# A change to a kernel

A Trainium2 kernel in raw Bass. Each change is traced through the code before it is run; then its result is given, and at the end why.

## The inputs

From the reference program:

~~~python
D_MODEL = 1024
BATCH = 1
SEQ = 512
DEPTH = 2
N_MIXERS = 2
N_CONV = (DEPTH + 1) // 2
N_ATTN = DEPTH // 2
CONV_WIDTH = 31
N_HEADS = 16
HEAD_DIM = D_MODEL // N_HEADS
BLOCK_Q = 128
PEER_HEADS = 8
PEER_DQ = 256
PEER_DQH = PEER_DQ // 2
N_KEYS = 128
N_EXPERTS = N_KEYS * N_KEYS
PEER_TOPK = 16
PEER_CHUNK = 128
ADA_CHUNKS = 6
EPS = 1e-6
kernel_name = 'hybrid_conv_stickbreak_peer_adaln'
_drawn_inputs = setup_inputs
def setup_inputs(seed: int = 0) -> dict:
    key = jax.random.key(seed)
    ks = jax.random.split(key, 24)
    D = D_MODEL
    n = jax.random.normal
    f = jnp.float32
    inv = D ** -0.5
    return {
        'x': n(ks[0], (BATCH, SEQ, D), f),
        'c': n(ks[1], (BATCH, D), f),
        'ada_w': n(ks[2], (DEPTH, D, ADA_CHUNKS * D), f) * (0.5 * inv),
        'ada_b': n(ks[3], (DEPTH, ADA_CHUNKS * D), f) * 0.01,
        'norm_mix_g': 1.0 + 0.02 * n(ks[4], (DEPTH, D), f),
        'norm_ffn_g': 1.0 + 0.02 * n(ks[5], (DEPTH, D), f),
        'cv_w_in': n(ks[6], (N_CONV, D, 2 * D), f) * inv,
        'cv_b_in': n(ks[7], (N_CONV, 2 * D), f) * 0.01,
        'cv_w_dw': n(ks[8], (N_CONV, CONV_WIDTH, D), f) * CONV_WIDTH ** -0.5,
        'cv_b_dw': n(ks[9], (N_CONV, D), f) * 0.01,
        'cv_ln_g': 1.0 + 0.02 * n(ks[10], (N_CONV, D), f),
        'cv_ln_b': n(ks[11], (N_CONV, D), f) * 0.01,
        'cv_w_out': n(ks[12], (N_CONV, D, D), f) * inv,
        'cv_b_out': n(ks[13], (N_CONV, D), f) * 0.01,
        'sb_w_qkv': n(ks[14], (N_ATTN, D, 3 * N_HEADS * HEAD_DIM), f) * inv,
        'sb_w_o': n(ks[15], (N_ATTN, N_HEADS * HEAD_DIM, D), f) * (N_HEADS * HEAD_DIM) ** -0.5,
        'pk_w_q': n(ks[16], (DEPTH, D, PEER_HEADS * PEER_DQ), f) * inv,
        'pk_keys': n(ks[17], (DEPTH, PEER_HEADS, 2, N_KEYS, PEER_DQH), f) * PEER_DQH ** -0.5,
        'pk_u': n(ks[18], (DEPTH, N_EXPERTS, D), f) * inv,
        'pk_v': n(ks[19], (DEPTH, N_EXPERTS, D), f),
        'final_g': 1.0 + 0.02 * n(ks[20], (D,), f),
    }
def setup_inputs(seed=0):
    import zlib
    import numpy as np
    out = dict(_drawn_inputs(seed))
    spreads = {}
    factors = {'norm_mix_g': 2.736,
     'cv_b_in': 4.221,
     'cv_b_dw': 3.205,
     'cv_ln_g': 2.922,
     'cv_ln_b': 4.126,
     'cv_b_out': 3.014,
     'final_g': 2.939}
    for name, (base, spread) in spreads.items():
        noise = np.random.default_rng([zlib.crc32(name.encode()), seed]).standard_normal(out[name].shape)
        drawn = base * np.exp(spread * noise) if base else spread * noise
        out[name] = __import__('jax').numpy.asarray(drawn.astype(out[name].dtype))
    for name, factor in factors.items():
        out[name] = (out[name] * factor).astype(out[name].dtype)
    return out
~~~

## The kernel

This version passes the check below. Parts that the changes do not touch are left out, as marked.

~~~python
from contextlib import ExitStack, contextmanager
import concourse.bass as bass
from concourse import mybir
F32 = mybir.dt.float32
I32 = mybir.dt.int32
U32 = mybir.dt.uint32
ALU = mybir.AluOpType
ACT = mybir.ActivationFunctionType
AX = mybir.AxisListType
P = 128
D = 1024
SEQ = 512
DEPTH = 2
KB = D // P
TILES = SEQ // P
HALF = 2 * P
WIDTH = 31
HEADS = 16
HD = D // HEADS
PAIRS = HEADS // 2
PH = 8
NK = 128
TOPK = 16
PICKS = PH * TOPK
EPS = 1e-6
# ... lines 26 to 42 stand in the diff
                  ("b_dw", KB), ("ln_g", KB), ("ln_b", KB)):
    COLS[_name] = (_at, _n)
    _at += _n
N_COLS = _at
ADA_CHUNKS = 6 * D // NC
ASIDE = 6
ADA_PIECES = ((0, 4), (4, 4), (8, 2), (10, 2), (12, 12))
QKV = [kind * 4 + j for j in range(4) for kind in range(3)]
CHAIN = ([("ada", 0, 0, range(ADA_CHUNKS - ASIDE)),
# ... lines 52 to 56 left out
CHUNKS = [(_s, _l, 0 if _s == "ada" else _h, _i) for _s, _l, _h, _k in CHAIN for _i in _k]
NUMBER = {_c: _n for _n, _c in enumerate(CHUNKS)}
# ... lines 59 to 61 left out
class Steps:
    def __init__(self, engine, sem, met):
        self.engine, self.sem, self.met, self.count, self.static = engine, sem, met, 0, 0
    def apart(self):
        self.engine.sem_inc(self.met, 1)
    def __call__(self, instruction):
        instruction.then_inc(self.sem, 1)
        self.count = self.count + 1
        self.static += 1
        self.engine.wait_ge(self.sem, self.count)
    def behind(self, instruction):
        instruction.then_inc(self.sem, 1)
        self.engine.wait_ge(self.sem, self.count)
        self.count = self.count + 1
        self.static += 1
    def free(self, instruction):
        instruction.then_inc(self.sem, 1)
        self.count = self.count + 1
        self.static += 1
    def settle(self):
        self.engine.wait_ge(self.sem, self.count)
    @contextmanager
    def loop(self, times, per):
        base, static = self.count, self.static
        with self.engine.Fori(0, times) as i:
            self.count = i * per + base
# ... lines 88 to 94 stand in the diff
            return ctx.enter_context(nc.sbuf_tensor(name, shape, dt))
        def ps(name):
            return ctx.enter_context(nc.psum_tensor(name, [P, 512], F32))
        def sem(name):
            return ctx.enter_context(nc.semaphore(name))
        x = sb("x", [P, TILES, D])
# ... lines 101 to 108 stand in the diff
        scratch = sb("scratch", [P, 3 * D])
        region = sb("region", [P, (SPARE + ROUND) * HALF])
        cols = sb("cols", [P, N_COLS])
        mod_cols = sb("mod_cols", [P, 4, KB])
        c_act = sb("c_act", [P, KB])
# ... lines 114 to 123 left out
        eps_col = sb("eps_col", [P, 1])
        sumsq = sb("sumsq", [P, 2, 2])
        root = sb("root", [P, 2, 2])
        rstd = sb("rstd", [P, 2, 2])
        iota_keys = sb("iota_keys", [P, NK])
# ... lines 129 to 135 stand in the diff
        top_i = sb("top_i", [P, 2, 2, TOPK], U32)
        top_f = sb("top_f", [P, 2, 2, TOPK])
        best_i = sb("best_i", [P, 2, TOPK], U32)
        place_i = sb("place_i", [P, 2, 2, TOPK], U32)
        place_f = sb("place_f", [P, 2, 2, TOPK])
# ... lines 141 to 145 left out
        xn = scratch[:, 0:D]
        qs = scratch[:, D:2 * D].rearrange("p (s n) -> p s n", s=2)
        y_tmps = scratch[:, 2 * D:3 * D].rearrange("p (c n) -> p c n", c=2)
        y_tmp = scratch[:, 2 * D + 512:3 * D]
        hot2 = scratch[:, 0:2 * GROUP * NK].rearrange("p (s t n) -> p s t n", s=2, t=GROUP)
        hot1 = scratch[:, 2 * GROUP * NK:2 * GROUP * (NK + ROUND)].rearrange("p (s t n) -> p s t n", s=2, t=GROUP)
# ... lines 152 to 163 stand in the diff
        q_t = region[:, 8192:10240].rearrange("p (k t) -> p k t", k=KB)
        beta = region[:, 10240:12288].rearrange("p (e t n) -> p e t n", e=2, t=2)
        a_t = region[:, 12288:14336].rearrange("p (e j q) -> p e j q", e=2, q=HALF)
        stay = region[:, 14336:16384].rearrange("p (e t n) -> p e t n", e=2, t=2)
        PAST = WIDTH - 1
        LONG = PAST + SEQ
        u_t = region[:, 0:KB * LONG].rearrange("p (k t) -> p k t", k=KB)
        c_ts = [region[:, 4336 + i * 2048:6384 + i * 2048].rearrange("p (k t) -> p k t", k=KB) for i in range(2)]
        ln_rstd = region[:, 8432:8688]
        b_out_row = region[0:1, 8704:9728]
        c_sq = region[:, 12800:14848].rearrange("p (k t) -> p k t", k=KB)
# ... lines 175 to 181 stand in the diff
        acc = [ps("acc0"), ps("acc1")]
        mid = [ps("mid0"), ps("mid1")]
        mean, var = out_e[1][:, 0:HALF], out_e[2][:, 0:HALF]
        def col(name, i=None, n=1):
            at, size = COLS[name]
            return cols[:, at:at + size] if i is None else cols[:, i + at:i + at + n]
        cols_in, x_in, b_out_in, g_ffn_in, final_in, keys_in = map(
            sem, ("cols_in", "x_in", "b_out_in", "g_ffn_in", "final_in", "keys_in"))
        consts_ready = sem("consts_ready")
        weights_in = [sem(f"weights_in{i}") for i in range(2)]
        bias_in = sem("bias_in")
        aside_in = [sem(f"aside_in{i}") for i in range(ASIDE)]
        aside_used = sem("aside_used")
        acc_full, acc_free, ada_used = sem("acc_full"), sem("acc_free"), sem("ada_used")
        c_silu_ready, c_pad_ready, ada_taken, ada_ready, cols_full, rows_full, mod_ready, rows_ready, rows_done = map(
            sem, ("c_silu_ready", "c_pad_ready", "ada_taken", "ada_ready", "cols_full", "rows_full", "mod_ready",
                  "rows_ready", "rows_done"))
        root_ready, rstd_ready, xn_ready, xn_t_full, h_t_ready, h_rows_ready = map(
            sem, ("root_ready", "rstd_ready", "xn_ready", "xn_t_full", "h_t_ready", "h_rows_ready"))
        conv_ready, mean_full, centred, squared, var_full, dev_ready, normed, silu_ready = map(
            sem, ("conv_ready", "mean_full", "centred", "squared", "var_full", "dev_ready", "normed", "silu_ready"))
        scores_full, scores_ready = map(sem, ("scores_full", "scores_ready"))
# ... lines 204 to 214 stand in the diff
            sem, ("picks_t_full", "picks_t_ready", "hots_ready", "gates_full", "gates_ready"))
        e_dots_full, e_gelu_ready, e_act_ready, vtab_used, e_out_full = map(
            sem, ("e_dots_full", "e_gelu_ready", "e_act_ready", "vtab_used", "e_out_full"))
        act_steps, dve_steps, pool_steps = sem("act_steps"), sem("dve_steps"), sem("pool_steps")
# ... lines 219 to 225 stand in the diff
            return CREDIT + IN_ACC[stage, l, h, i] + 1
        def half_no(l, h):
            return 2 * l + h
        def norm_no(l, h, which, tt):
            return ((l * 2 + which) * 2 + h) * 2 + tt
        N_NORMS = 4 * 2 * DEPTH
        PK = {(l, h): half_no(l, h) * 8 for l in range(DEPTH) for h in range(2)}
        quarters = [slice(0, KB // 2), slice(KB // 2, KB)]
# ... lines 234 to 239 stand in the diff
            src = {("ada", 0): a["ada0"], ("ada", 1): a["ada1"], ("glu", 0): a["w_in"], ("out", 0): a["w_out"],
                   ("pk", 0): a["pk0"], ("qkv", 1): a["w_qkv"], ("out", 1): a["w_o"], ("pk", 1): a["pk1"]}
            def load(n):
                stage, l, h, i = CHUNKS[n]
                if (stage, l, h) == ("qkv", 1, 0) and i in QKV[:2]:
                    sp.wait_ge(vtab_used, l * NK - 1 + n % 2)
                elif n >= 2:
                    before = CHUNKS[n - 2]
                    if before[0] == "ada":
                        sp.wait_ge(ada_used, OF_ADA[before] + 1)
                    else:
                        sp.wait_ge(acc_full, IN_ACC[before] + 1)
                sp.dma_start(weights[:, n % 2, :], src[stage, l][i, :, :]).then_inc(weights_in[n % 2], 16)
            def tables(l):
                def u_in_(i, s):
# ... lines 255 to 261 stand in the diff
                    else:
                        sp.wait_ge(acc_full, len(IN_ACC) - 1 + s)
                    u_in_(s, s)
                    v_in_(s, s)
                sp.wait_ge(e_dots_full, dense_no(l, 0) + 1)
                u_in_(2, 0)
                def pair(i, more):
                    for s in range(2):
                        n = i * 2 + s + dense_no(l, 0)
                        if s == 0 or more:
                            sp.wait_ge(e_dots_full, n)
                            u_in_(i * 2 + (s + 1), 1 - s)
                        sp.wait_ge(vtab_used, n - 1)
# ... lines 275 to 278 left out
            for n in range(len(CHUNKS)):
                load(n)
                at = CHUNKS[n]
                if at == ("ada", 0, 0, 1):
                    sp.dma_start(ada_bias[:, :], a["ada_b"][0, :].rearrange("(i n) -> i n", n=NC)).then_inc(bias_in, 16)
                    sp.dma_start(x[:, :, :], a["x"].rearrange("(t p) d -> p t d", p=P)).then_inc(x_in, 16)
                    sp.dma_start(b_out_row, a["b_out"].rearrange("(o n) -> o n", o=1)).then_inc(b_out_in, 16)
                    sp.dma_start(g_ffn_row, a["g_ffn"][0, :].partition_broadcast(P)).then_inc(g_ffn_in, 16)
                if at[:3] == ("ada", 0, 0) and at[3] % 2 == 1 and at[3] // 2 < ASIDE:
                    i = at[3] // 2
                    sp.dma_start(aside[i], a["ada0"][ADA_CHUNKS - ASIDE + i, :, :]).then_inc(aside_in[i], 16)
                if at == ("glu", 0, 0, 1):
                    sp.wait_ge(aside_used, 1)
                    sp.dma_start(sub_keys, a["keys0"]).then_inc(keys_in, 16)
                if at == ("ada", 1, 0, 1):
                    sp.wait_ge(ada_ready, 1)
                    sp.dma_start(ada_bias[:, :], a["ada_b"][1, :].rearrange("(i n) -> i n", n=NC)).then_inc(bias_in, 16)
                if at == CHUNKS[NUMBER["qkv", 1, 0, QKV[0]] - 1]:
                    tables(0)
                if at == ("qkv", 1, 0, QKV[1]):
# ... lines 299 to 305 stand in the diff
            sp.dma_start(final_row, a["final_g"].partition_broadcast(P)).then_inc(final_in, 16)
            for t in range(TILES):
                sp.wait_ge(out_ready, t + 1)
                sp.dma_start(out[t * P:(t + 1) * P, :], x[:, t, :]).then_inc(stored, 16)
            sp.wait_ge(stored, 16 * TILES)
        @block.gpsimd
        def _(pool):
# ... lines 313 to 323 left out
                                 allow_small_or_imprecise_dtypes=True))
            steps(nc.gpsimd.memset(ones_mean[:, :], 1.0 / D))
            steps(nc.gpsimd.memset(zero_row[:, :], 0.0))
            steps(nc.gpsimd.memset(ones_row[:, :], 1.0))
# ... lines 328 to 373 stand in the diff
            pe.sem_inc(scores_ready, CREDIT)
            pe.sem_inc(gates_ready, CREDIT)
            pe.wait_ge(consts_ready, 1)
            def chunk_in(stage, l, h, i):
# ... lines 378 to 380 left out
                return weights[:, n % 2, :], acc[m % 2]
            def by_token(stage, l, h, i, lhs, bias=None):
                w, to = chunk_in(stage, l, h, i)
                for tt in range(2):
                    if bias is not None:
# ... lines 386 to 418 left out
            def ada(l, first, count):
                if l and first == 0:
                    pe.wait_ge(rows_ready, 8 * l)
                for n in range(first, first + count):
                    at = NUMBER["ada", l, 0, n]
                    pe.wait_ge(weights_in[at % 2], 16 * (at // 2 + 1))
                    ada_chunk(l, n, weights[:, at % 2, :]).then_inc(ada_used, 1)
# ... lines 426 to 431 left out
            def spread_rows(l):
                if l:
                    pe.wait_ge(x_dense, l)
                    pe.wait_ge(x_gather, l)
# ... lines 436 to 463 left out
            def score(l, h, i):
# ... lines 465 to 467 left out
                for tt in range(2):
                    for c in range(2):
                        at = tt * 2 * NK + c * NK
                        last = nc.tensor.matmul(mid[i % 2][:, at:at + NK], qs[:, i % 2, c * HALF + tt * P:c * HALF + (tt + 1) * P],
                                                sub_keys[:, i * (2 * NK) + c * NK:i * (2 * NK) + (c + 1) * NK], start=True, stop=True)
                last.then_inc(scores_full, 1)
# ... lines 474 to 488 left out
            def first_attention():
# ... lines 490 to 520 left out
                pe.wait_ge(rows_done, DEPTH)
# ... lines 522 to 531 left out
            def second_attention():
# ... lines 533 to 544 left out
                for head in range(HEADS):
# ... lines 546 to 559 left out
                    blocks = keys_seen(1) // P
# ... lines 561 to 569 left out
            def peer(l):
                pe.wait_ge(picks_ready, 4 * l + 4)
                pe.wait_ge(mod_ready, 2)
                for m in range(3):
                    for tt in range(2):
                        src = pick_key[:, tt, m, :] if m < 2 else pick_gate[:, 0, tt, :]
                        at = m * HALF + tt * P
# ... lines 577 to 582 left out
                def gates_group(i, s):
                    n = i * 2 + (l * ROUNDS * GROUPS + s)
                    pe.wait_ge(hots_ready, n + 1)
                    pe.wait_ge(gates_ready, n + 1)
# ... lines 587 to 589 left out
                    last.then_inc(gates_full, 1)
                def u_block(pair, s):
                    pe.wait_ge(utab_in[s], pair * 16 + (dense_no(l, 0) // 2 + 1) * 16)
                    n = pair * 2 + (dense_no(l, 0) + s)
                    if type(n) is not int or n >= 2:
                        pe.wait_ge(e_gelu_ready, n - 1)
# ... lines 596 to 598 left out
                    last.then_inc(e_dots_full, 1)
                def v_block(pair, s):
                    pe.wait_ge(vtab_in[s], pair * 16 + (dense_no(l, 0) // 2 + 1) * 16)
                    pe.wait_ge(e_act_ready, pair * 2 + (dense_no(l, 0) + s + 1))
# ... lines 603 to 685 left out
        def _(act):
# ... lines 687 to 690 left out
            def roots(h, t):
                for tt in range(2):
                    steps(nc.scalar.activation(xn[:, :], x[:, t + tt, :], ACT.Square, accum_out=sumsq[:, h, tt:tt + 1]))
                nc.scalar.activation(root[:, h, :], sumsq[:, h, :], ACT.Sqrt, scale=1.0 / D, bias=eps_col[:, :]).then_inc(root_ready, 1)
            def scaled(h, tt):
                nc.scalar.activation(xn[:, :], x[:, 2 * h + tt, :], ACT.Copy, scale=rstd[:, h, tt:tt + 1]).then_inc(xn_ready, 1)
            def squares(l, h, which):
# ... lines 698 to 701 left out
                else:
                    act.wait_ge(*((x_gather, l) if h else (x_dense, l)))
# ... lines 704 to 720 left out
            def spread_rows(l):
                rows = [g1_row, sh2_row, sc2_row, g2_row]
# ... lines 723 to 732 left out
            def square_dev(h):
                for n, blocks in enumerate(quarters):
                    act.wait_ge(centred, 2 * h + n + 1)
                    nc.scalar.activation(c_sq[:, blocks, :], c_ts[h][:, blocks, :], ACT.Square).then_inc(squared, 1)
# ... lines 737 to 745 left out
            def take(h, j, kind):
# ... lines 747 to 752 left out
                nc.scalar.activation(to, two, ACT.Copy).then_inc(acc_free, 1)
            def first_attention():
                def sigmoids(head):
                    e = head % 2
                    for tt in range(2):
                        n = (tt + 1) * P
                        act.wait_ge(z_full, 2 * head + 2)
                        for to, sign in ((stay, -1), (beta, 1)):
                            last = nc.scalar.activation(to[:, e, tt, 0:n], out_e[2 * e][:, tt * P:tt * P + n], ACT.Sigmoid,
                                                        scale=sign * HD ** -0.5)
# ... lines 763 to 771 left out
                def head_out(head):
                    p, e = head // 2, head % 2
                    act.wait_ge(o_full, head + 1)
                    nc.scalar.activation(q_t[e * HD:(e + 1) * HD, p:p + 1, :],
                                         mid[e][e * HD:(e + 1) * HD, 0:HALF].unsqueeze(1), ACT.Copy).then_inc(o_ready, 1)
# ... lines 777 to 786 left out
            def second_attention():
# ... lines 788 to 794 left out
                def head_out(head, p, e, more):
                    if more:
                        sigmoids(head + 1, 1 - e)
                    for tt in range(2):
                        n = (2 + tt + 1) * P
                        act.wait_ge(a_t_full, (head + HEADS) * 2 + (tt + 1))
                        nc.scalar.activation(a_t[:, e, 0:n // P, tt * P:(tt + 1) * P],
                                             acc[tt][:, 0:n].rearrange("p (j q) -> p j q", q=P), ACT.Copy).then_inc(a_t_ready, 1)
                    act.wait_ge(o_full, head + (HEADS + 1))
                    nc.scalar.activation(q_t[e * HD:(e + 1) * HD, bass.ds(p, 1), :],
                                         mid[e][e * HD:(e + 1) * HD, 0:HALF].unsqueeze(1), ACT.Copy).then_inc(o_ready, 1)
# ... lines 806 to 811 left out
            def take_q(l, h, i):
                act.wait_ge(acc_full, full("pk", l, h, i))
                nc.scalar.activation(qs[:, i % 2, :], acc[IN_ACC["pk", l, h, i] % 2][:, :], ACT.Copy).then_inc(acc_free, 1)
            def take_scores(l, h, i):
                act.wait_ge(scores_full, PK[l, h] + i + 1)
                nc.scalar.activation(scores[h][:, :, i * (2 * NK):(i + 1) * (2 * NK)],
                                     mid[i % 2][:, :].rearrange("p (t n) -> p t n", t=2), ACT.Copy).then_inc(scores_ready, 1)
# ... lines 819 to 824 left out
                        between[i]()
                take_scores(l, h, PH - 1)
            def exps(l, h):
                for tt in range(2):
# ... lines 829 to 871 stand in the diff
            squares(0, 0, 0)
            squares(0, 1, 0)
            ada(0)
            norm(0, 0, 0)
# ... lines 876 to 917 left out
            for t in range(TILES):
                h = t // 2
                if t % 2 == 0:
                    act.wait_ge(*((x_gather, DEPTH) if h else (x_dense, DEPTH)))
# ... lines 922 to 928 left out
        def _(dve):
            steps = Steps(dve, dve_steps, dve_waits_met)
            tt_op, ts_op = nc.vector.tensor_tensor, nc.vector.tensor_scalar
            stt_op = nc.vector.scalar_tensor_tensor
# ... lines 933 to 937 left out
            def spread_columns(l):
                dve.wait_ge(ada_taken, l + 1)
                dve.wait_ge(bias_in, 16 * (l + 1))
                tt_op(ada_rows[:, :], ada_rows[:, :], ada_bias[:, :], ALU.add).then_inc(ada_ready, 1)
# ... lines 942 to 946 left out
                at = l * KB
                steps(stt_op(out=mod_cols[:, 1, :], in0=mod_cols[:, 1, :], scalar=1.0, in1=col("g_mix", at, KB),
                             op0=ALU.add, op1=ALU.mult))
                stt_op(out=mod_cols[:, 3, :], in0=mod_cols[:, 3, :], scalar=1.0, in1=col("g_ffn", at, KB),
                       op0=ALU.add, op1=ALU.mult).then_inc(mod_ready, 1)
            def scale_row(l):
                dve.wait_ge(rows_ready, 8 * (l + 1))
                dve.wait_ge(g_ffn_in, 16 * (l + 1))
                stt_op(out=sc2_row, in0=sc2_row, scalar=1.0, in1=g_ffn_row, op0=ALU.add, op1=ALU.mult).then_inc(rows_done, 1)
                dve.wait_ge(rows_done, l + 1)
            def gather_rows(l, tt):
                dve.wait_ge(xn_ready, norm_no(l, 1, 1, tt) + 1)
                steps(tt_op(h_rows[:, tt, :], xn[:, :], sc2_row, ALU.mult))
                tt_op(h_rows[:, tt, :], h_rows[:, tt, :], sh2_row, ALU.add).then_inc(h_rows_ready, 1)
            def residual(l, h, i):
                m = IN_ACC["out", l, h, i]
                dve.wait_ge(acc_full, full("out", l, h, i))
                at = slice(i * NC, (i + 1) * NC)
                both = y_tmp[:, :].rearrange("p (t n) -> p t n", t=2)
# ... lines 966 to 968 left out
                tt_op(to, to, both, ALU.add).then_inc(acc_free, 1)
                dve.wait_ge(acc_free, free("out", l, h, i))
            def conv(h, i, taps):
# ... lines 972 to 986 left out
                if taps[-1] == WIDTH - 1:
                    dve.sem_inc(conv_ready, 1)
# ... lines 989 to 1000 left out
            def attention(h):
                def head_weights(head, e):
# ... lines 1003 to 1012 left out
                    for tt, n in enumerate(keys):
                        if tt:
                            steps.settle()
                        tt_op(beta[:, e, tt, 0:n - 1], beta[:, e, tt, 0:n - 1], stay[:, e, tt, 1:n], ALU.mult).then_inc(a_ready, 1)
# ... lines 1017 to 1019 left out
            def rank(l, h, head):
# ... lines 1021 to 1028 left out
                def both(step, *at):
                    for tt in range(2):
                        steps.behind(step(tt, *at))
# ... lines 1032 to 1035 left out
                def list_(tt, c):
                    at = head * (2 * NK) + c * NK
                    return scores[h][:, tt, at:at + NK]
                dve.wait_ge(scores_ready, PK[l, h] + head + 1 + CREDIT)
# ... lines 1040 to 1070 left out
            def less_best(h):
                steps.settle()
                for tt in range(2):
                    gates = pick_gate[:, h, tt, :].rearrange("p (h k) -> p h k", h=PH)
                    steps(nc.vector.tensor_copy(gate_max[:, h, tt, :].unsqueeze(2), gates[:, :, 0:1]))
                    tt_op(gates, gates, gate_max[:, h, tt, :].unsqueeze(2).to_broadcast([P, PH, TOPK]), ALU.subtract
                          ).then_inc(best_ready, 1)
            def softmax(l, h):
                for tt in range(2):
                    gates = pick_gate[:, h, tt, :].rearrange("p (h k) -> p h k", h=PH)
                    dve.wait_ge(exp_ready, 2 * half_no(l, h) + tt + 1)
                    steps(nc.vector.tensor_reduce(gate_sum[:, h, tt, :], gates, axis=AX.X, op=ALU.add))
# ... lines 1083 to 1115 stand in the diff
                                pick_t[:, 0, tokens].unsqueeze(2).to_broadcast(wide), ALU.is_equal))
# ... lines 1117 to 1157 stand in the diff
                        for tt in range(2):
                            for c in range(2):
                                steps.behind(tt_op(y_tmps[:, c, :], out_e[2 * tt + c][:, :], g2_row[:, c * 512:(c + 1) * 512], ALU.mult))
                            for c in range(2):
                                half = slice(c * 512, (c + 1) * 512)
                                steps.behind(tt_op(x[:, tt, half], x[:, tt, half], y_tmps[:, c, :], ALU.add))
                        steps.settle()
                        dve.sem_inc(x_dense, 1)
                    for c in range(2):
                        add_gather(g, c)
                dve.sem_inc(x_gather, 1)
            dve.wait_ge(c_silu_ready, 1)
            steps(nc.vector.memset(c_pad[:, :, :], 0.0))
            nc.vector.tensor_copy(c_pad[:, :, ADA_CHUNKS - 1:ADA_CHUNKS], c_act[:, :].unsqueeze(2)).then_inc(c_pad_ready, 1)
# ... lines 1172 to 1242 left out
            for t in range(TILES):
# ... lines 1244 to 1247 left out
                tt_op(x[:, t, :], xn[:, :], final_row, ALU.mult).then_inc(out_ready, 1)
def kernel(**inputs):
    import numpy as np
    import concourse.bacc as bacc
    from concourse.bass_utils import run_bass_kernel_spmd
    a = {k: np.asarray(v) for k, v in inputs.items()}
    def chunked(w):
        n = w.shape[1]
        return np.ascontiguousarray(w.reshape(KB, P, n // NC, NC).transpose(2, 1, 0, 3)).reshape(n // NC, P, CHUNK)
    def column(v):
        return v.reshape(-1, P).T
    w_in = a["cv_w_in"][0].reshape(D, 2, KB, P).transpose(0, 2, 1, 3).reshape(D, 2 * D)
    arrays = {
# ... lines 1261 to 1267 stand in the diff
                                column(a["cv_b_dw"][0]), column(a["cv_ln_g"][0]), column(a["cv_ln_b"][0])], axis=1),
    }
    arrays["u_t"] = a["pk_u"].reshape(DEPTH * NK, NK, KB, P).transpose(0, 3, 2, 1).reshape(DEPTH * NK, P, D)
    for l in range(DEPTH):
        arrays[f"ada{l}"] = chunked(a["ada_w"][l])
        arrays[f"pk{l}"] = chunked(a["pk_w_q"][l])
        arrays[f"keys{l}"] = a["pk_keys"][l].transpose(3, 0, 1, 2).reshape(P, PH * 2 * NK)
    nc = bacc.Bacc("TRN2", target_bir_lowering=False, num_devices=1)
    feeds, aps = {}, {}
    for name, array in arrays.items():
        array = np.ascontiguousarray(array)
# ... lines 1279 to 1284 left out
~~~

## The check

Each version is built for the chip and then run in the instruction-level simulator with its race detector on. The run must end, and the outputs must be finite and agree with the reference within bounds. A version can fail by a data race, a semaphore race, a deadlock, NaN or inf, wrong values, a read of memory that it has not written, or a refusal by the build. The simulator fills memory that was never written with NaN and refuses most reads of bytes that still belong to an earlier tile.

## Change 1, to the kernel above

~~~diff
--- before.py
+++ after.py
@@ -26,17 +26,15 @@
 LOWEST = -3.0e38
 NC = 256
 CHUNK = KB * NC
-UR = 8
-VR = 4
-BATCH = 8
-BATCHES = PICKS // BATCH
+SLOTS = 6
+BODY = 12
+LIST = 12
 ROUNDS = 2
 ROUND = NK // ROUNDS
 GROUP = 8
 GROUPS = HALF // GROUP
 SPARE = 2
 QUAD = 4
-PER_BATCH = NK // (2 * BATCHES)
 COLS = {}
 _at = 0
 for _name, _n in (("c", KB), ("g_mix", DEPTH * KB), ("g_ffn", DEPTH * KB), ("b_in", 2 * KB), ("w_dw", KB * WIDTH),
@@ -88,7 +86,7 @@
             yield i
             assert self.static - static == per, (self.static - static, per)
         self.count, self.static = base + times * per, static + times * per
-assert GROUP * ROUND <= 512 and BATCHES % 2 == 0 and SPARE * QUAD == GROUP and QUAD * ROUND == HALF
+assert GROUP * ROUND <= 512 and SPARE * QUAD == GROUP and QUAD * ROUND == HALF
 def build(nc, a, out):
     with ExitStack() as ctx:
         def sb(name, shape, dt=F32):
@@ -101,8 +99,7 @@
         mod_rows = sb("mod_rows", [P, 3 * D])
         g1_row, sh2_row, sc2_row = (mod_rows[:, i * D:(i + 1) * D] for i in range(3))
         g2_row = sb("g2_row", [P, D])
-        u_rows = sb("u_rows", [P, UR, D])
-        v_rows = sb("v_rows", [P, VR, D])
+        rows = sb("rows", [P, SLOTS, 2 * D])
         weights = sb("weights", [P, 2, CHUNK])
         h_rows = sb("h_rows", [P, 2, D])
         h_t = sb("h_t", [P, KB, HALF])
@@ -129,7 +126,7 @@
         pick_idx = sb("pick_idx", [P, 2, PICKS], I32)
         pick_gate = sb("pick_gate", [P, 2, 2, PICKS])
         pick_key = sb("pick_key", [P, 2, 2, PICKS])
-        idx_now = sb("idx_now", [P, 2, 2, BATCH], I32)
+        idx_now = sb("idx_now", [P, 2, LIST], I32)
         dots = sb("dots", [P, PICKS])
         acts = sb("acts", [P, PICKS])
         top = sb("top", [P, 2, 2, TOPK])
@@ -152,12 +149,10 @@
         y = mod_rows[:, 0:D]
         pick_t = mod_rows[:, D:D + 3 * HALF].rearrange("p (m t) -> p m t", m=3)
         e_act = mod_rows[:, 2 * D:2 * D + 2 * HALF].rearrange("p (s t) -> p s t", s=2)
-        aside = ([u_rows[:, i:i + 2, :].rearrange("p r n -> p (r n)") for i in range(0, UR, 2)] +
-                 [v_rows[:, i:i + 2, :].rearrange("p r n -> p (r n)") for i in range(0, VR, 2)])[:ASIDE]
-        sub_keys = u_rows[:, 0:2, :].rearrange("p r n -> p (r n)")
-        scores = [u_rows[:, 2:6, :].rearrange("p r n -> p (r n)").rearrange("p (t n) -> p t n", t=2),
-                  v_rows[:, 0:4, :].rearrange("p r n -> p (r n)").rearrange("p (t n) -> p t n", t=2)]
-        h_w = u_rows[:, 6:8, :].rearrange("p r n -> p (r n)").rearrange("p (k t) -> p k t", k=KB)
+        aside = [rows[:, i, :] for i in range(ASIDE)]
+        sub_keys = rows[:, 0, :]
+        scores = [rows[:, i:i + 2, :] for i in (1, 3)]
+        h_w = rows[:, 5, :].rearrange("p (k t) -> p k t", k=KB)
         columns_of = [h_t, h_w]
         keys_t = region[:, 0:4096].rearrange("p (k t) -> p k t", k=KB)
         values = region[:, 4096:8192].rearrange("p (t n) -> p t n", t=TILES)
@@ -175,7 +170,7 @@
         g_ffn_row = region[:, 15360:16384]
         final_row = region[:, 0:1024]
         rank_room = [[r[:, tt * 1024:(tt + 1) * 1024] for tt in range(2)]
-                     for r in (region[:, 10240:12288], u_rows[:, 2:4, :].rearrange("p r n -> p (r n)"))]
+                     for r in (region[:, 10240:12288], rows[:, 1, :])]
         gates_0 = region[:, SPARE * HALF:].rearrange("p (i t) -> p i t", t=HALF)
         gates_1 = region[:, 0:ROUND * HALF].rearrange("p (q i r) -> p q i r", i=ROUND, r=QUAD)
         out_e = [ps(f"out_e{i}") for i in range(4)]
@@ -204,11 +199,8 @@
         best_ready, exp_ready, picks_ready = map(sem, ("best_ready", "exp_ready", "picks_ready"))
         z_full, sigs_ready, a_ready, a_t_full, a_t_ready, o_full, o_ready = map(
             sem, ("z_full", "sigs_ready", "a_ready", "a_t_full", "a_t_ready", "o_full", "o_ready"))
-        u_in = [sem(f"u_in{i}") for i in range(UR)]
-        v_in = [sem(f"v_in{i}") for i in range(VR)]
-        u_used, v_used = sem("u_used"), sem("v_used")
-        dots_ready, gelu_ready, acts_ready, x_dense, x_gather = map(
-            sem, ("dots_ready", "gelu_ready", "acts_ready", "x_dense", "x_gather"))
+        row_in = [sem(f"row_in{i}") for i in range(SLOTS)]
+        dotted, row_used, acts_ready, x_dense, x_gather = map(sem, ("dotted", "row_used", "acts_ready", "x_dense", "x_gather"))
         utab_in = [sem(f"utab_in{i}") for i in range(2)]
         vtab_in = [sem(f"vtab_in{i}") for i in range(2)]
         picks_t_full, picks_t_ready, hots_ready, gates_full, gates_ready = map(
@@ -219,7 +211,6 @@
         pool_waits_met, dve_waits_met = sem("pool_waits_met"), sem("dve_waits_met")
         out_ready, stored = sem("out_ready"), sem("stored")
         CREDIT = 2
-        U_CREDIT, V_CREDIT = BATCH, BATCH
         def full(stage, l, h, i):
             return IN_ACC[stage, l, h, i] + 1
         def free(stage, l, h, i):
@@ -234,6 +225,10 @@
         block = ctx.enter_context(nc.Block())
         def dense_no(l, g, i=0):
             return (l * ROUNDS + g) * ROUND + i
+        ALL_PICKS = 2 * PICKS
+        LOOPS = ROUND // BODY
+        def landed(l, k, r):
+            return k * 16 + 16 * (1 + l * (ALL_PICKS // SLOTS + (r < ALL_PICKS % SLOTS)))
         @block.sync
         def _(sp):
             sp.dma_start(cols[:, :], a["cols"]).then_inc(cols_in, 16)
@@ -255,7 +250,7 @@
                     sp.dma_start(weights[:, s, 0:D], a["u_t"][bass.ds(i + l * NK, 1), :, :].rearrange("a p n -> p (a n)")
                                  ).then_inc(utab_in[s], 16)
                 def v_in_(i, s):
-                    sp.dma_start(weights[:, s, D:2 * D], a["pk_v"][bass.ds((i + l * NK) * NK, NK), :]).then_inc(vtab_in[s], 16)
+                    sp.dma_start(weights[:, s, D:2 * D], a["uv"][bass.ds((i + l * NK) * NK, NK), D:2 * D]).then_inc(vtab_in[s], 16)
                 for s in range(2):
                     if l == 0:
                         sp.wait_ge(ada_used, len(OF_ADA) - 1 + s)
@@ -299,7 +294,7 @@
                     sp.wait_ge(e_act_ready, NK)
                     sp.dma_start(g_ffn_row, a["g_ffn"][1, :].partition_broadcast(P)).then_inc(g_ffn_in, 16)
                 if at == ("qkv", 1, 0, QKV[5]):
-                    sp.wait_ge(u_used, 2 * PICKS + U_CREDIT)
+                    sp.wait_ge(row_used, ALL_PICKS)
                     sp.dma_start(sub_keys, a["keys1"]).then_inc(keys_in, 16)
             tables(1)
             sp.wait_ge(e_act_ready, DEPTH * NK)
@@ -328,46 +323,35 @@
             steps(nc.gpsimd.iota(iota_keys[:, :], pattern=[[1, NK]], base=0, channel_multiplier=0,
                                  allow_small_or_imprecise_dtypes=True))
             nc.gpsimd.memset(eps_col[:, :], EPS).then_inc(consts_ready, 1)
-            pool.sem_inc(u_used, U_CREDIT)
-            pool.sem_inc(v_used, V_CREDIT)
-            def stage_indices(q, b, par, dst):
-                steps(nc.gpsimd.tensor_copy(idx_now[:, dst, par, :], pick_idx[:, q % 2, bass.ds(b * BATCH, BATCH)]))
-            def u_row(q, b, par, r):
-                pool.wait_ge(u_used, (b + q * BATCHES) * BATCH + (r + 1 + U_CREDIT - UR))
+            def row(l, n, r, par, at):
+                if l or type(n) is not int or n >= SLOTS:
+                    pool.wait_ge(row_used, n + (l * ALL_PICKS + 1 - SLOTS))
                 steps.apart()
-                nc.gpsimd.indirect_dma_start(u_rows[:, r, :], None, a["pk_u"], bass.IndirectOffsetOnAxis(
-                    ap=idx_now[:, 0, par, r:r + 1], axis=0)).then_inc(u_in[r], 16)
-            def v_row(q, b, par, r):
-                pool.wait_ge(v_used, (b + q * BATCHES) * BATCH + (r + 1 + V_CREDIT - VR))
+                nc.gpsimd.indirect_dma_start(rows[:, r, :], None, a["uv"], bass.IndirectOffsetOnAxis(
+                    ap=idx_now[:, par, at:at + 1], axis=0)).then_inc(row_in[r], 16)
+            def some(l, tile, first, count, par, offset):
+                n = first + (tile * PICKS + l * ALL_PICKS)
+                if type(first) is not int or n:
+                    pool.wait_ge(row_used, n - 4)
                 steps.apart()
-                nc.gpsimd.indirect_dma_start(v_rows[:, r % VR, :], None, a["pk_v"], bass.IndirectOffsetOnAxis(
-                    ap=idx_now[:, 1, par, r:r + 1], axis=0)).then_inc(v_in[r % VR], 16)
-            def indices(q, b, par, dst):
-                pool.wait_ge(*((u_used, (b + q * BATCHES) * BATCH + (1 + U_CREDIT - BATCH)) if dst == 0 else
-                               (v_used, (b + q * BATCHES) * BATCH + (1 + V_CREDIT - BATCH))))
-                steps.apart()
-                stage_indices(q, b, par, dst)
-            def both(q, b, par, after):
-                indices(q, b, par, 1)
-                if after:
-                    indices(*after, 1 - par, 0)
-                for r in range(BATCH):
-                    if after:
-                        u_row(*after, 1 - par, r)
-                    v_row(q, b, par, r)
-            for q in range(2 * DEPTH):
-                if q % 2 == 0:
-                    l = q // 2
-                    pool.wait_ge(picks_ready, 4 * l + 4)
-                    pool.wait_ge(scores_full, PK[l, 1] + 8)
-                    indices(q, 0, 0, 0) if q else stage_indices(q, 0, 0, 0)
-                    for r in range(BATCH):
-                        u_row(q, 0, 0, r)
-                with steps.loop(BATCHES // 2 - 1, 4) as i:
-                    for par in range(2):
-                        both(q, i * 2 + par, par, (q, i * 2 + (par + 1)))
-                both(q, BATCHES - 2, 0, (q, BATCHES - 1))
-                both(q, BATCHES - 1, 1, (q + 1, 0) if q % 2 == 0 else None)
+                steps(nc.gpsimd.tensor_copy(idx_now[:, par, 0:count], pick_idx[:, tile, bass.ds(first, count)]))
+                for j in range(count):
+                    row(l, first + (tile * PICKS + j), (offset + j) % SLOTS, par, j)
+            BOTH = 2 * LIST
+            for l in range(DEPTH):
+                pool.wait_ge(picks_ready, 4 * l + 4)
+                pool.wait_ge(scores_full, PK[l, 1] + 8)
+                some(l, 0, 0, LIST, 0, 0)
+                with steps.loop(PICKS // BOTH - 1, 2) as i:
+                    for n in range(2):
+                        some(l, 0, i * BOTH + LIST * (n + 1), LIST, 1 - n, 0)
+                some(l, 0, PICKS - 20, LIST, 1, 0)
+                some(l, 0, PICKS - 8, 8, 0, 0)
+                some(l, 1, 0, 4, 1, 2)
+                with steps.loop(PICKS // BOTH, 2) as i:
+                    for n in range(2):
+                        some(l, 1, i * BOTH + (LIST * n + 4), LIST, n, 0)
+                some(l, 1, PICKS - 4, 4, 0, 0)
         @block.tensor
         def _(pe):
             pe.sem_inc(acc_free, CREDIT)
@@ -829,43 +813,52 @@
                     j = 2 * half_no(l, h) + tt
                     act.wait_ge(best_ready, j + 1)
                     nc.scalar.activation(pick_gate[:, h, tt, :], pick_gate[:, h, tt, :], ACT.Exp).then_inc(exp_ready, 1)
-            def row_gelu(q, b):
-                act.wait_ge(dots_ready, b + (q * BATCHES + 1))
-                at = bass.ds(b * BATCH, BATCH)
-                nc.scalar.activation(acts[:, at], dots[:, at], ACT.Gelu).then_inc(gelu_ready, 1)
+            def row_acts(l, tile, b):
+                n = b * 2
+                act.wait_ge(dotted, n + (l * ALL_PICKS + tile * PICKS + 2))
+                steps(nc.scalar.activation(acts[:, bass.ds(n, 2)], dots[:, bass.ds(n, 2)], ACT.Gelu))
+                for j in range(2):
+                    one = bass.ds(n + j, 1)
+                    last = nc.scalar.activation(acts[:, one], acts[:, one], ACT.Copy, scale=pick_gate[:, 1, tile, one])
+                last.then_inc(acts_ready, 1)
             def peer(l):
                 act.wait_ge(picks_t_full, l + 1)
                 nc.scalar.activation(pick_t[:, 0:2, :].rearrange("p m t -> p (m t)"), mid[0][:, :], ACT.Copy)
                 nc.scalar.activation(pick_t[:, 2, :], mid[1][:, 0:HALF], ACT.Copy).then_inc(picks_t_ready, 1)
-                def take_gates(g, i, s):
-                    act.wait_ge(gates_full, i * 2 + ((l * ROUNDS + g) * GROUPS + s + 1))
+                def take_gates(g, n, s):
+                    act.wait_ge(gates_full, n + ((l * ROUNDS + g) * GROUPS + 1))
                     if g == 0:
-                        nc.scalar.activation(gates_0[:, :, bass.ds(i * (2 * GROUP) + s * GROUP, GROUP)],
+                        nc.scalar.activation(gates_0[:, :, bass.ds(n * GROUP, GROUP)],
                                              mid[s][:, :].rearrange("p (t i) -> p i t", t=GROUP), ACT.Copy
                                              ).then_inc(gates_ready, 1)
                     else:
-                        act.wait_ge(e_act_ready, i * 4 + (dense_no(l, 0) + 2 * s + 1))
-                        nc.scalar.activation(gates_1[:, bass.ds(i * (2 * SPARE) + s * SPARE, SPARE), :, :],
+                        act.wait_ge(e_act_ready, n * 2 + (dense_no(l, 0) + 1))
+                        nc.scalar.activation(gates_1[:, bass.ds(n * SPARE, SPARE), :, :],
                                              mid[s][:, :].rearrange("p (q r i) -> p q i r", q=SPARE, r=QUAD), ACT.Copy
                                              ).then_inc(gates_ready, 1)
                 with act.Fori(0, GROUPS // 2) as i:
                     for s in range(2):
-                        take_gates(0, i, s)
-                row_gelu(2 * l, 0)
-                for g in range(ROUNDS):
-                    q = 2 * l + g
-                    def blocks(b):
-                        for n in range(PER_BATCH):
-                            act.wait_ge(e_dots_full, b * PER_BATCH + (dense_no(l, g) + n + 1))
-                            nc.scalar.activation(e_act[:, n % 2, :], acc[n % 2][:, 0:HALF], ACT.Gelu).then_inc(e_gelu_ready, 1)
-                            if g == 0 and n % 2:
-                                take_gates(1, b, n // 2)
-                    with act.Fori(0, BATCHES - 1) as b:
-                        blocks(b)
-                        row_gelu(q, b + 1)
-                    blocks(BATCHES - 1)
-                    if g == 0:
-                        row_gelu(q + 1, 0)
+                        take_gates(0, i * 2 + s, s)
+                row_acts(l, 0, 0)
+                def blocks(g, first, count, group=0, end=False):
+                    for j in range(count):
+                        b = first + j
+                        act.wait_ge(e_dots_full, b + (dense_no(l, g) + 1))
+                        nc.scalar.activation(e_act[:, j % 2, :], acc[j % 2][:, 0:HALF], ACT.Gelu).then_inc(e_gelu_ready, 1)
+                        if g == 0 and j % 2:
+                            take_gates(1, group + j // 2, j // 2 % 2)
+                        if not end or j < count - 1:
+                            row_acts(l, g, b + 1)
+                        elif g == 0:
+                            row_acts(l, 1, 0)
+                times = ROUND // BODY
+                with steps.loop(times, BODY) as i:
+                    blocks(0, i * BODY, BODY, i * (BODY // 2))
+                blocks(0, times * BODY, ROUND - times * BODY, times * BODY // 2, True)
+                blocks(1, 0, 2)
+                with steps.loop(times, BODY) as i:
+                    blocks(1, i * BODY + 2, BODY)
+                blocks(1, times * BODY + 2, 2, 0, True)
             def ada(l):
                 act.wait_ge(*((ada_used, len(OF_ADA)) if l else (aside_used, 1)))
                 nc.scalar.activation(ada_rows[:, :], out_e[0][0:ADA_CHUNKS, 0:NC], ACT.Copy).then_inc(ada_taken, 1)
@@ -1083,33 +1076,27 @@
                     steps(nc.vector.reciprocal(gate_inv[:, h, tt, :], gate_sum[:, h, tt, :]))
                     tt_op(gates, gates, gate_inv[:, h, tt, :].unsqueeze(2).to_broadcast([P, PH, TOPK]), ALU.mult
                           ).then_inc(picks_ready, 1)
-            def u_dot(q, b, r):
-                dve.wait_ge(u_in[r], (b + q * BATCHES) * 16 + 16)
-                stt_op(out=u_rows[:, r, :], in0=u_rows[:, r, :], scalar=1.0, in1=h_rows[:, q % 2, :], op0=ALU.mult, op1=ALU.mult,
-                       accum_out=dots[:, bass.ds(b * BATCH + r, 1)]).then_inc(u_used, 1)
-            def dots_done(q, b):
-                dve.wait_ge(u_used, (b + q * BATCHES) * BATCH + (BATCH + U_CREDIT))
-                dve.sem_inc(dots_ready, 1)
-            def weigh(q, b):
-                dve.wait_ge(gelu_ready, b + (q * BATCHES + 1))
-                at = bass.ds(b * BATCH, BATCH)
-                tt_op(acts[:, at], acts[:, at], pick_gate[:, 1, q % 2, at], ALU.mult).then_inc(acts_ready, 1)
-                dve.wait_ge(acts_ready, b + (q * BATCHES + 1))
-            def v_add(q, b, r):
-                n = (b + q * BATCHES) * BATCH + r
-                dve.wait_ge(v_in[r % VR], (b + q * BATCHES) * (16 * BATCH // VR) + 16 * (r // VR + 1))
-                dve.wait_ge(v_used, n + V_CREDIT)
-                stt_op(out=y[:, :], in0=v_rows[:, r % VR, :], scalar=acts[:, bass.ds(b * BATCH + r, 1)], in1=y[:, :],
-                       op0=ALU.mult, op1=ALU.add).then_inc(v_used, 1)
+            def u_dot(l, tile, b, e, k, r):
+                dve.wait_ge(row_in[r], landed(l, k, r))
+                stt_op(out=rows[:, r, 0:D], in0=rows[:, r, 0:D], scalar=1.0, in1=h_rows[:, tile, :], op0=ALU.mult, op1=ALU.mult,
+                       accum_out=dots[:, bass.ds(b * 2 + e, 1)]).then_inc(dotted, 1)
+            def v_add(l, tile, b, e, r):
+                n = b * 2 + (l * ALL_PICKS + tile * PICKS + e)
+                if e == 0:
+                    dve.wait_ge(acts_ready, b + ((l * 2 + tile) * ROUND + 1))
+                if type(n) is not int or n:
+                    dve.wait_ge(row_used, n)
+                stt_op(out=y[:, :], in0=rows[:, r, D:2 * D], scalar=acts[:, bass.ds(b * 2 + e, 1)], in1=y[:, :],
+                       op0=ALU.mult, op1=ALU.add).then_inc(row_used, 1)
             def add_gather(g, c):
                 half = slice(c * 512, (c + 1) * 512)
                 steps(tt_op(y_tmp[:, :], y[:, half], g2_row[:, half], ALU.mult))
                 steps(tt_op(x[:, 2 + g, half], x[:, 2 + g, half], y_tmp[:, :], ALU.add))
             def peer(l):
                 dve.wait_ge(picks_t_ready, l + 1)
-                def hots(g, i, s):
-                    dve.wait_ge(gates_ready, i * 2 + ((l * ROUNDS + g) * GROUPS + s + 1))
-                    tokens = bass.ds(i * (2 * GROUP) + s * GROUP, GROUP)
+                def hots(g, n, s):
+                    dve.wait_ge(gates_ready, n + ((l * ROUNDS + g) * GROUPS + 1))
+                    tokens = bass.ds(n * GROUP, GROUP)
                     wide = [P, GROUP, ROUND]
                     full = [P, GROUP, NK]
                     steps(tt_op(hot1[:, s, :, :], iota_keys[:, g * ROUND:(g + 1) * ROUND].unsqueeze(1).to_broadcast(wide),
@@ -1117,41 +1104,50 @@
                     tt_op(hot1[:, s, :, :], hot1[:, s, :, :], pick_t[:, 2, tokens].unsqueeze(2).to_broadcast(wide), ALU.mult)
                     tt_op(hot2[:, s, :, :], iota_keys[:, :].unsqueeze(1).to_broadcast(full),
                           pick_t[:, 1, tokens].unsqueeze(2).to_broadcast(full), ALU.is_equal).then_inc(hots_ready, 1)
+                with steps.loop(GROUPS // 2, 2) as i:
+                    for s in range(2):
+                        hots(0, i * 2 + s, s)
                 dve.wait_ge(h_rows_ready, 2 * l + 2)
-                pairs = GROUPS // 2 // BATCH
-                for r in range(BATCH):
-                    with steps.loop(pairs, 2) as i:
-                        for s in range(2):
-                            hots(0, i + r * pairs, s)
-                    u_dot(2 * l, 0, r)
-                dots_done(2 * l, 0)
+                for e in range(2):
+                    u_dot(l, 0, 0, e, 0, e)
+                def blocks(g, first, count, turn, group=0, end=False):
+                    for j in range(count):
+                        b = first + j
+                        at = 2 * j if type(first) is not int else 2 * (first + g * ROUND + j)
+                        k = (lambda n: turn + n // SLOTS) if type(first) is not int else (lambda n: n // SLOTS)
+                        e_now = e_act[:, j % 2, :]
+                        if g == 0:
+                            gate = region[:, bass.ds(b * HALF + SPARE * HALF, HALF)]
+                        else:
+                            gate = gates_1[:, :, bass.ds(b, 1), :]
+                            e_now = e_now.rearrange("p (q r) -> p q r", r=QUAD).unsqueeze(2)
+                        dve.wait_ge(e_gelu_ready, b + (dense_no(l, g) + 1))
+                        tt_op(e_now, e_now, gate, ALU.mult).then_inc(e_act_ready, 1)
+                        if g == 0 and j % 2 == 0:
+                            hots(1, group + j // 2, j // 2 % 2)
+                        for e in range(2):
+                            n = at + 2 + e
+                            if not end or j < count - 1:
+                                u_dot(l, g, b + 1, e, k(n), n % SLOTS)
+                            elif g == 0:
+                                u_dot(l, 1, 0, e, k(n), n % SLOTS)
+                        for e in range(2):
+                            v_add(l, g, b, e, (at + e) % SLOTS)
+                times = ROUND // BODY
+                turns = 2 * BODY // SLOTS
                 for g in range(ROUNDS):
-                    q = 2 * l + g
                     steps(nc.vector.memset(y[:, :], 0.0))
                     dve.wait_ge(gates_ready, (l * ROUNDS + g + 1) * GROUPS + CREDIT)
-                    def four(b, after):
-                        weigh(q, b)
-                        for n in range(PER_BATCH):
-                            e_now = e_act[:, n % 2, :]
-                            if g == 0:
-                                gate = region[:, bass.ds(b * (PER_BATCH * HALF) + (SPARE + n) * HALF, HALF)]
-                            else:
-                                gate = gates_1[:, :, bass.ds(b * PER_BATCH + n, 1), :]
-                                e_now = e_now.rearrange("p (q r) -> p q r", r=QUAD).unsqueeze(2)
-                            dve.wait_ge(e_gelu_ready, b * PER_BATCH + (dense_no(l, g) + n + 1))
-                            tt_op(e_now, e_now, gate, ALU.mult).then_inc(e_act_ready, 1)
-                            if g == 0 and n % 2 == 0:
-                                hots(1, b, n // 2)
-                            for r in range(n * BATCH // PER_BATCH, (n + 1) * BATCH // PER_BATCH):
-                                if after:
-                                    u_dot(*after, r)
-                                v_add(q, b, r)
-                        if after:
-                            dots_done(*after)
-                    with steps.loop(BATCHES - 1, PER_BATCH // 2 if g == 0 else 0) as b:
-                        four(b, (q, b + 1))
-                    four(BATCHES - 1, (q + 1, 0) if g == 0 else None)
-                    dve.wait_ge(v_used, (q + 1) * PICKS + V_CREDIT)
+                    if g == 0:
+                        with steps.loop(times, BODY // 2) as i:
+                            blocks(0, i * BODY, BODY, i * turns, i * (BODY // 2))
+                        blocks(0, times * BODY, ROUND - times * BODY, 0, times * BODY // 2, True)
+                    else:
+                        blocks(1, 0, 2, 0)
+                        with steps.loop(times, 0) as i:
+                            blocks(1, i * BODY + 2, BODY, i * turns + (PICKS + 4) // SLOTS)
+                        blocks(1, times * BODY + 2, 2, 0, 0, True)
+                    dve.wait_ge(row_used, l * ALL_PICKS + (g + 1) * PICKS)
                     dve.wait_ge(gates_ready, (l + 1) * ROUNDS * GROUPS + CREDIT)
                     if g == ROUNDS - 1:
                         dve.wait_ge(e_out_full, l + 1)
@@ -1261,7 +1257,7 @@
         "x": a["x"][0], "w_in": chunked(w_in), "w_out": chunked(a["cv_w_out"][0]),
         "w_qkv": chunked(a["sb_w_qkv"][0]), "w_o": chunked(a["sb_w_o"][0]),
         "b_out": a["cv_b_out"][0], "g_ffn": a["norm_ffn_g"], "final_g": a["final_g"], "ada_b": a["ada_b"],
-        "pk_u": a["pk_u"].reshape(DEPTH * NK * NK, D), "pk_v": a["pk_v"].reshape(DEPTH * NK * NK, D),
+        "uv": np.concatenate([a["pk_u"], a["pk_v"]], axis=2).reshape(DEPTH * NK * NK, 2 * D),
         "cols": np.concatenate([column(a["c"][0]), column(a["norm_mix_g"].reshape(-1)), column(a["norm_ffn_g"].reshape(-1)),
                                 column(a["cv_b_in"][0]),
                                 a["cv_w_dw"][0].reshape(WIDTH, KB, P).transpose(2, 1, 0).reshape(P, KB * WIDTH),
~~~

### Trace

1. Hunks in order.
- Constants: `SLOTS = 6`, `BODY = 12`, `LIST = 12` replace UR, VR, BATCH, BATCHES and PER_BATCH; the assert is shortened.
- Buffers: `rows` [P,6,2048] replaces u_rows and v_rows; `idx_now` becomes [P,2,12]; aside, sub_keys, scores, h_w and one rank_room become views of `rows`.
- Semaphores: `row_in[6]`, `dotted`, `row_used` replace u_in, v_in, u_used, v_used, dots_ready, gelu_ready; the credits go; `landed` is new.
- Sync: table V blocks come from `uv[..., D:2*D]`; the keys1 load waits on `row_used`.
- Pool: `row`, `some` and a new list schedule.
- ACT: `row_acts` (Gelu, then two scaled Copies) after each dense block; `take_gates` takes a group number.
- DVE: `u_dot`, `v_add`, `hots` and `blocks` in bodies of 12.
- Host: `uv` is the concatenation of pk_u and pk_v.

2. Space and views. Old rows: (8+4)*1024 = 12288 floats; new: 6*2048 = 12288. `idx_now` shrinks from 32 to 24. CHUNK is 2048, so `aside[i]` is one slot, as is `sub_keys` (8*2*128 = 2048). `scores` are [P,2,2048] at slots 1-2 and 3-4; `h_w` is slot 5, 8*256 = 2048. `rank_room[1]` lies over half of scores[0], as formerly. Shapes agree.

3. Do first gathers overwrite live views? `pool.wait_ge(picks_ready, 4 * l + 4)` puts the ranks, which read the scores, behind; `pool.wait_ge(scores_full, PK[l, 1] + 8)` puts behind the PE reads of sub_keys, and the query matmuls that read h_w come before those scores. Conversely, for layer 1, `sp.wait_ge(row_used, ALL_PICKS)` holds keys1 until 256 adds are done; the score copies follow keys1, so slots 1-4 follow too. h_w is half 1, whose norm waits on `x_gather`. Closed.

4. Pool lists, layer 0. Tile 0: 0 (par 0); the loop of 128//24-1 = 4 gives 12, 24, ..., 84, 96; then 108 (par 1, 12), 120 (par 0, 8). Tile 1: 0 (par 1, 4, offset 2); five trips give 4, 16, ..., 100, 112; then 124 (par 0, 4). All 256 picks are covered once. Slots: 108 and 120 are multiples of 6; 128 % 6 = 2 matches the offset; 132 % 6 = 0; 252 % 6 = 0. Each loop trip makes two `steps`, matching `per` 2.

5. Is `idx_now` overwritten while a gather still reads it? The wait is `row_used >= n - 4`. At n = 128 (par 1) the former par 1 list ended at 119; 124 adds exceed 120. At n = 132 (par 0) the former ended at 127; 128 adds suffice exactly. At n = 252 the former par 0 list ended at 239; 248 suffices. At layer 1, n = 256 the wait of 252 alone would miss picks 252-255, but `picks_ready` for layer 1 lies behind keys1 and so behind 256 adds. Closed.

6. Slot reuse inside a layer: pick n waits `n + 1 - 6` = n-5 adds, so pick n-6 has been added, and its u_dot came earlier in the same DVE FIFO. Layer 1 starts at slot 0 while the last layer 0 user of slot 0 was pick 252; the wait of 251 is short, yet the chain of step 5 covers it.

7. Landing counts. 256 = 42*6+4, so slots 0-3 get 43 gathers and slots 4-5 get 42; `landed` adds exactly that for l = 1. Only one gather per slot is in flight, with its own semaphore, as the Trainium skill's DMA page asks.

8. DVE indices. g = 0 loop: pick 24i+n, slot n % 6, k = 4i + n//6. Trip 0 block 0 dots picks 2, 3 with k 0; trip 4 block 11 has n = 24, 25, slots 0, 1, k = 20, pick 120. Tail: at = 120..126, ending with u_dot of 128, 129 in slots 2, 3, k = 21. g = 1: blocks 0, 1 are static from 128; the loop starts at pick 132 with turn (128+4)//6 = 22; the tail is blocks 62, 63, at = 252, 254, with no dot after 255. All agree with step 4.

9. Steps counts. `hots` has one `steps`. Body g = 0: six hots, `per` 6; 5*6+2 = 32 = GROUPS. g = 1 has none and `per` 0. ACT: twelve `row_acts` per body, one `steps` each, `per` 12. Assertions hold. Parities hold because 12, 2 and 62 are even and group steps of 6 keep `mid[s]` right.

10. Does the feed deadlock? Finishing block b's adds needs dots through pick 2b+3. The wait n-4 (n even) completes block (n-6)/2, whose dots reach n-3, already gathered. Row wait n-5 needs no more. ACT after Gelu b waits for the dots of b+1, which DVE makes in its block b, needing only `e_gelu_ready` b and, for even b, `hots(1, b/2)`, whose wait with CREDIT 2 asks only for the group two earlier. v_add of b needs `acts_ready` b+1, issued after ACT's block b-1. Initially ACT drains all `take_gates(0)` while DVE makes all 32 hots, then `row_acts(l, 0, 0)`. No cycle in the printed parts; the PE order is left out and unchanged.

11. `take_gates(1, n)` overwrites region blocks 2n and 2n+1, where gates_0 blocks 2n-2 and 2n-1 lie. `e_act_ready >= 2n+1` follows block 2n's multiply. ACT reaches it after Gelu 2n+1, so DVE can reach it. Closed.

12. `hots(0)` now precedes the `h_rows_ready` wait. hot2 overlays `xn`. gather_rows reads xn under `steps(...)`, which waits for completion; its second op touches only h_rows, and the h_rows wait still stands before the first `u_dot`. PE reads of xn and qs precede `picks_t_ready`. Closed.

13. dots and acts. Gelu waits `dotted` = 2b+2 within the tile; dotted rises in DVE FIFO order. `steps` separates Gelu from the in-place Copies, and `last.then_inc` covers both by ACT's FIFO. Tile 1 overwrites columns 0, 1: the gather of pick 128 needed 123 adds, so the tile 0 readers are done. `pick_gate[:, 1, ...]` reaches ACT through picks_ready, PE and `picks_t_full`. `acts_ready` counts 64 per tile, matching the wait.

14. y: the memset is waited; each v_add waits `row_used >= n`. The loop's first wait is for 0 and the memset's `steps` closes it. Group end waits `l*256+(g+1)*128`, the true count.

15. Operands. Copy with a [P,1] pointer scale is legal on ScalarE and is used by `scaled`; here its offset is register-held, and the Trainium skill does not say anything against that. The `uv` columns D:2D are pk_v; indices are unchanged because both tables keep their row order.

16. Weighing. Counts, slots, parities and waits all close. The riskiest new access is the slot gather over a row still in use, closed by `pool.wait_ge(row_used, n + (l * ALL_PICKS + 1 - SLOTS))`, with the layer seam closed by `picks_ready`. The residue is the register-offset scale on ACT and the unprinted PE order. The forecast is a pass.

Verdict before the run: it passes the check (chance of passing: 82 in 100).

### Result

The version passed the check. It also gave the right result on a Trainium2 chip.

## Why change 1 passed

A near version failed with a data race:

~~~text
RaceCondition: Single-core race (core 0)
READ(acts) without proper synchronization with prior op WRITE(acts) which is Activation instruction #278, but this READ is only synchronized with Activation instructions through #277.
Prior Instruction I-5695 : ACT Activation out=[dt.float32@acts_set:R[Activation_tmp_5693][[128, 128], [1, 2]]] in=[dt.float32@dots_set:R[Activation_tmp_5691][[128, 128], [1, 2]], 0, 1, 0] func=ActivationFunctionType.Gelu  update:S[act_steps]++1
[cut]
~~~

From that version to this one:

~~~diff
--- before.py
+++ after.py
@@ -853,9 +853,9 @@
                             row_acts(l, 1, 0)
                 times = ROUND // BODY
-                with act.Fori(0, times) as i:
+                with steps.loop(times, BODY) as i:
                     blocks(0, i * BODY, BODY, i * (BODY // 2))
                 blocks(0, times * BODY, ROUND - times * BODY, times * BODY // 2, True)
                 blocks(1, 0, 2)
-                with act.Fori(0, times) as i:
+                with steps.loop(times, BODY) as i:
                     blocks(1, i * BODY + 2, BODY)
                 blocks(1, times * BODY + 2, 2, 0, True)
~~~

The place that broke most easily is ACT's `row_acts`: a Gelu writes two columns of `acts`, and the next two Copies on the same engine read them. Same-engine order is not enough. The Gelu is wrapped in `steps(...)`, which increments `act_steps` and waits for `self.count`.

That count must be right inside a runtime loop. `steps.loop(times, BODY)` sets `self.count = i * per + base`, so in trip i the wait asks for base + 12i + (1 to 12). Each body of 12 blocks makes 12 `steps`, so the assertion holds.

The near version used `act.Fori(0, times)`. There the Python count advances once while the body is traced, so every trip waits for the first trip's values. From the second trip on these are already met, and the wait holds nothing. The message fits: a READ of `acts` is "only synchronized with Activation instructions through #277", while the Gelu I-5695 is #278, with update `S[act_steps]++1`. The reading instruction is cut; likely it is the Copy after that Gelu.

The deciding rule, that a wait which earlier increments already meet does not cover the producer, comes from the code and the message. The Trainium skill gives a stale read as measured for a ScalarE accumulator output used as the next op's `scale`. This version passed on the chip; no chip run of the near version is shown.

The trace in hindsight. The forecast was right. Steps 9 and 13 decided it: "twelve `row_acts` per body, one `steps` each, `per` 12" and "`steps` separates Gelu from the in-place Copies". Step 9 treats the loop as a count to assert, without saying that its base per trip is what keeps the wait alive.

Step 5 stands: its "the former par 1 list ended at 119; 124 adds exceed 120" is sound, but "`picks_ready` for layer 1 lies behind keys1" rests on left-out lines.

Step 6 is right in "the wait of 251 is short, yet the chain": pick 256 waits for 251 adds, and pick 252 needs 253, so short is correct.

Steps 10 and 12 rest on left-out PE lines. Step 12 is also inexact in "its second op touches only h_rows": that op reads `sh2_row` too, which lies in `mod_rows` and not under hot2, so the conclusion stands. The pass settles the doubt over the register-offset scale.

To carry over. When same-engine waits inside a runtime loop use a counter kept in Python, check that each trip's wait value grows by the increments one trip makes, and that the loop helper, not a bare loop, sets it.
